# A change to a kernel

A Trainium2 kernel in raw Bass. Each change is traced through the code before it is run; then its result is given, and at the end why.

## The inputs

From the reference program:

~~~python
D_MODEL = 2048
BATCH = 1
SEQ = 256
DEPTH = 1
HEAD_DIM = 128
DIL_GROUPS = ((128, 1), (512, 4), (2048, 16))
HEADS_PER_DIL_GROUP = 4
N_HEADS_A = HEADS_PER_DIL_GROUP * len(DIL_GROUPS)
N_HEADS_B = 4
WIDTH_A = N_HEADS_A * HEAD_DIM
WIDTH_B = N_HEADS_B * HEAD_DIM
A_OUT = HEADS_PER_DIL_GROUP * HEAD_DIM
D_IN = 3 * WIDTH_A + 3 * WIDTH_B + 2 * D_MODEL
D_FF = 5632
CONV_WIDTH = 3
PLE_DIM = 256
BLOCK = 128
RMS_EPS = 1e-6
ALIBI_MAX = 8.0
N_Q_HEADS = 16
N_KV_HEADS = 2
HEAD_DIM_2 = 64
Q_PER_KV = N_Q_HEADS // N_KV_HEADS
WINDOW = 128
ATTN_WIDTH = N_Q_HEADS * HEAD_DIM_2
KV_WIDTH = N_KV_HEADS * HEAD_DIM_2
SSM_GROUP = 16
SSM_GROUPS = 32
SSM_WIDTH = SSM_GROUP * SSM_GROUPS
SSM_STATE = 64
DT_MIN = 0.001
DT_MAX = 0.1
IN_COLS = ATTN_WIDTH + 2 * KV_WIDTH + SSM_WIDTH + 2 * D_MODEL
NEG_BIG = -1e30
_drawn_inputs = setup_inputs
def setup_inputs(seed=0):
    out = dict(first_inputs(seed))
    for name, value in second_inputs(seed + 1).items():
        if name != "x":
            out[name + "_2"] = value
    return out
def setup_inputs(seed=0):
    import zlib
    import numpy as np
    out = dict(_drawn_inputs(seed))
    spreads = {}
    factors = {'conv_b': 6.741,
     'attn_norm_g_2': 8.0,
     'b_in_2': 8.0,
     'attn_sinks_2': 8.0,
     'ssm_a_re_2': 64.0,
     'ssm_a_im_2': 64.0,
     'ssm_log_dt_2': 64.0,
     'ssm_b_re_2': 64.0,
     'ssm_b_im_2': 64.0,
     'ssm_c_re_2': 64.0,
     'ssm_c_im_2': 64.0,
     'b_glu_2': 8.0,
     'ffn_norm_g_2': 5.733,
     'conv_b_2': 8.0,
     'final_norm_g_2': 7.775}
    for name, (base, spread) in spreads.items():
        noise = np.random.default_rng([zlib.crc32(name.encode()), seed]).standard_normal(out[name].shape)
        drawn = base * np.exp(spread * noise) if base else spread * noise
        out[name] = __import__('jax').numpy.asarray(drawn.astype(out[name].dtype))
    for name, factor in factors.items():
        out[name] = (out[name] * factor).astype(out[name].dtype)
    return out
~~~

## The kernel

This version passes the check below. Parts that the changes do not touch are left out, as marked.

~~~python
import math
from contextlib import ExitStack
import numpy as np
import concourse.bass as bass
from concourse import mybir
F32 = mybir.dt.float32
F32R = mybir.dt.float32r
I32 = mybir.dt.int32
ALU = mybir.AluOpType
ACT = mybir.ActivationFunctionType
AX = mybir.AxisListType
P = 128
TOK = 256
D = 2048
DT = D // P
FF = 5632
FT = FF // P
EPS = 1e-6
NEG = -1e30
PIECE_KT = 4
GROUP = 256
RING = 4
# ... lines 23 to 46 left out
TAB = {"dist0": (0, BLK), "dist1": (BLK, BLK), "dist2": (2 * BLK, BLK), "penb": (3 * BLK, BLK),
       "distw": (4 * BLK, BLK),
       "tri": (5 * BLK, P), "ident": (5 * BLK + P, P), "ones": (5 * BLK + 2 * P, P)}
# ... lines 50 to 53 left out
for _name, _n in (("g_mix_pre", 16), ("g_mix_post", 16), ("g_ffn_pre", 16), ("g_ffn_post", 16),
                  ("attn_norm_g_2", 16), ("ffn_norm_g_2", 16), ("final_norm_g_2", 16),
                  ("conv_w", 3 * 88), ("conv_b", 88), ("conv_w_2", 3 * 44), ("conv_b_2", 44),
                  ("b_in_2", 46), ("b_glu_2", 8), ("ssm_d_2", 4), ("attn_sinks_2", 16),
                  ("ssm_a_re_2", 16), ("ssm_a_im_2", 16), ("ssm_log_dt_2", 16)):
    PAR[_name] = (_at, _n)
    _at += _n
PAR_COLS = _at
class Stage:
    def __init__(self, name, slots, bodies, x, x_ready, evac):
# ... lines 64 to 70 stand in the diff
        assert self.ppb % RING == 0
    def walk(self, first):
        crossed = self.crossed if first else ()
        return list(crossed) + [(s, j) for s, n in enumerate(self.pieces) for j in range(n) if (s, j) not in crossed]
    def through(self, i, s):
        if isinstance(i, int) and i == 0:
            return max(n for n, (at, _) in enumerate(self.walk(True)) if at == s) + 1
        return i * self.ppb + sum(self.pieces[:s + 1])
def place(stages):
    piece = group = 0
    done = {"act": 0, "dve": 0}
    owner, before, last = [], [], {}
    for st in stages:
        st.piece0, st.group0, st.evac0 = piece, group, done[st.evac]
        n = st.bodies * len(st.slots)
# ... lines 86 to 92 left out
        piece += st.bodies * st.ppb
        group += n
    for st in stages:
        st.owner, st.before = owner, before
    return piece, group
def build(nc, a, out):
    with ExitStack() as ctx:
        def sb(name, shape, dt=F32, scope=ctx):
            return scope.enter_context(nc.sbuf_tensor(name, shape, dt))
        def sem(name):
            return ctx.enter_context(nc.semaphore(name))
        hT = sb("hT", [P, DT, TOK])
# ... lines 105 to 116 left out
        w_hi = sb("w_hi", [P, RING, PIECE_KT, GROUP], F32R)
        sb("before_w_lo", [P, 32])
        w_lo = sb("w_lo", [P, RING, PIECE_KT, GROUP], F32R)
# ... lines 120 to 130 left out
        COLUMNS = (1, 6)
# ... lines 132 to 134 left out
        def param(name, j):
            return par[:, PAR[name][0] + j:PAR[name][0] + j + 1]
        def param_at(name, j):
            return par[:, bass.ds(PAR[name][0] + j, 1)]
        ident, ones, tri = table("ident"), table("ones"), table("tri")
# ... lines 140 to 153 left out
        mT, eT, tmp, sg, sq_x = over(
# ... lines 155 to 157 left out
        pooled = lambda n: n - (n > 2)
        sq_slot = lambda n, k: squares_of(n)[:, 2 * k:2 * k + 2, :]
        sq_sum = lambda n: squares_of(n)[:, 4:6, :]
# ... lines 161 to 178 left out
        bank = [ctx.enter_context(nc.psum_tensor(f"bank{i}", [P, 512], F32)) for i in range(2)]
        ps_a = [ctx.enter_context(nc.psum_tensor(f"ps_a{i}", [P, 512], F32)) for i in range(2)]
        ps_t = [ctx.enter_context(nc.psum_tensor(f"ps_t{i}", [P, 512], F32)) for i in range(2)]
        ps_o = ctx.enter_context(nc.psum_tensor("ps_o", [P, 512], F32))
        ps_n = ctx.enter_context(nc.psum_tensor("ps_n", [P, 512], F32))
# ... lines 184 to 188 left out
        hi_ready, lo_ready = sem("hi_ready"), sem("lo_ready")
        piece_used = sem("piece_used")
        evacuated = {"act": sem("evac_act"), "dve": sem("evac_dve")}
        x_hi_ready = sem("x_hi_ready")
        split_ready = sem("split_ready")
        f_ready = sem("f_ready")
        consts, halved = sem("consts"), sem("halved")
        gained = sem("gained")
        resid_ready = sem("resid_ready")
# ... lines 198 to 203 stand in the diff
        gated, gated_hi = sem("gated"), sem("gated_hi")
        biased_ready = sem("biased_ready")
        v_turned, v_kept = sem("v_turned"), sem("v_kept")
        sc_ready, sc_read, s_max = sem("sc_ready"), sem("sc_read"), sem("s_max")
        p_exp, recip_ready, p_norm = sem("p_exp"), sem("recip_ready"), sem("p_norm")
        p_turned, pt_kept = sem("p_turned"), sem("pt_kept")
# ... lines 210 to 226 left out
        stored, weighted = sem("stored"), sem("weighted")
        def cols(w, kt, x0, step, at=0):
# ... lines 229 to 233 left out
        SPLIT = {}
# ... lines 235 to 253 left out
        st_out = Stage("out", pair("w_out"), 4, act_x, main_x(SPLIT["merged"]), "act")
# ... lines 255 to 269 left out
        st_down2 = Stage("down2", quad("w_down_2", FT), 2, f_x, lambda j: (f_ready, 22 + 2 * j + 2), "dve")
        stages = [st_in, st_mix, st_rest, st_branch, st_out, st_up, st_down, st_ple, st_gate,
                  st_in2, st_in2b, st_glu, st_in2c, st_branch2, st_out2, st_up2, st_down2]
        for st in (st_up, st_gate, st_up2):
            st.crossed = CROSSED
        st_in.crossed, st_in.spare, st_in.written_out, st_in.hi_first = ACROSS, ps_a, 2, 0
        st_in.late = {11: [(0, 0)], 12: [(0, 1)], 15: [(1, 0)]}
# ... lines 277 to 292 stand in the diff
            if st.banks is not None:
                kind, n = st.banks[s % len(st.banks)]
                return (bank if kind == "bank" else ps_t)[n]
            return bank[(st.group0 + s) % 2]
        def with_epilogue(eng, st, piece, epilogue, beside=None, carried=None, carry_at=None, ahead=0, late=None):
            n = len(st.slots)
            def body(i, first):
                for at, (s, j) in enumerate(st.walk(first)):
                    if not (first and at < ahead):
                        piece(i, at, s)
                    if isinstance(i, int) and beside:
                        beside(i * st.ppb + at)
                    if first and carried:
                        at0 = min(3, st.pieces[0] - 1) if carry_at is None else carry_at
                        for n_carried, one_carried in enumerate(carried if isinstance(carried, tuple) else (carried,)):
                            if at == at0 + 3 * n_carried:
                                one_carried()
                    if isinstance(i, int) and (late or st.late):
                        for e in (late or st.late).get(i * st.ppb + at, ()) if epilogue else ():
                            epilogue(*e)
                    elif j == min(3, st.pieces[s] - 1) and epilogue and not (first and s < st.lag):
                        epilogue(i if s >= st.lag else i - 1, (s - st.lag) % n)
            bodies(eng, st, body)
            if epilogue and st.lag == 2:
                return (lambda: epilogue(st.bodies - 1, n - 2)), (lambda: epilogue(st.bodies - 1, n - 1))
            return (lambda: epilogue(st.bodies - 1, n - 1)) if epilogue else None
        def stack_u(eng, m):
            k, rows = m % STATE_RING, slice(32 * (m % STATE_BLOCK), 32 * (m % STATE_BLOCK) + 32)
            at = m // STATE_BLOCK % 2
            for j, half in enumerate((u_hi, u_lo, u_hi)):
                eng.dma_start(u_stack[32 * j:32 * j + 32, k, :].bitcast(F32), half[rows, at, :].bitcast(F32)).then_inc(u_landed[k], 16)
        block = ctx.enter_context(nc.Block())
        @block.sync
        def _(sp):
            sp.dma_start(par[:, 0:DT], a["params"][:, 0:DT]).then_inc(first_landed, 16)
            for st in stages:
# ... lines 329 to 359 left out
                def matrices(n):
                    for c in which(lambda c: at_chunk(c) - 3, 4, n):
                        sp.wait_ge(piece_used, st_down.piece0)
# ... lines 363 to 367 left out
                def body(i, first, st=st):
                    at_row = [col(i) if isinstance(i, int) else sp.snap(col(i)) for _, col, _, _ in st.slots]
                    for at, (s, j) in enumerate(st.walk(first)):
                        w, _, kt, _ = st.slots[s]
                        q = st.piece0 + i * st.ppb + at
                        k = at % RING
                        n = min(PIECE_KT, kt - j * PIECE_KT)
                        if not (first and st.piece0 + at < RING):
                            sp.wait_ge(lo_ready, q - RING + 1)
                            sp.sem_inc(slots_freed, 1)
                        c0 = j * PIECE_KT * GROUP
                        sp.dma_start(w_raw[:, k, 0:n, :].rearrange("p k n -> p (k n)"),
                                     w[bass.ds(at_row[s], P), c0:c0 + n * GROUP]).then_inc(raw_landed[k], 16)
                        if st is st_in2:
                            states(at)
                        if st is st_down:
                            matrices(i * st.ppb + at)
                        if st is st_in and first and 1 <= at < 4:
                            if at == 1:
                                sp.wait_ge(x_landed[0], 16)
                            sp.dma_start(hT[:, 4 * at:4 * at + 4, :], a["xT"][:, 4 * at:4 * at + 4, :]
                                         ).then_inc(x_landed[at], 16)
                        if st is st_in and first and at == 4:
                            sp.dma_start(ones, a["tables"][:, ONES_AT:]).then_inc(ones_landed, 16)
                        if st is st_in and isinstance(i, int) and i == 1 and at == 2:
                            sp.dma_start(par[:, DT:], a["params"][:, DT:]).then_inc(par_landed, 16)
                        if st is st_in and isinstance(i, int) and i == 1 and at == 5:
                            sp.dma_start(tab[:, 0:ONES_AT], a["tables"][:, 0:ONES_AT]).then_inc(tab_landed, 16)
                        if st is st_mix and at == 0:
                            sp.dma_start(pT[:, :, :], a["pT"]).then_inc(p_landed, 16)
                bodies(sp, st, body)
            for n, (t, k) in enumerate(STORES):
                if n % 2 == 0:
                    sp.wait_ge(split_ready, at + n + 1)
                    sp.dma_start(out[:, t:t + k, :], hT[:, t:t + k, :]).then_inc(stored, 16)
            sp.wait_ge(stored, 16 * len(STORES))
        @block.tensor
        def _(pe):
            def mm(o, l, r, start, stop):
                return pe.matmul(o, l, r, start=start, stop=stop, skip_group_check=True)
            def stream(st, beside=None, inside=None):
                xh, xl = st.x
                def body(i, first):
                    for at, (s, j) in enumerate(st.walk(first)):
                        _, _, kt, x0 = st.slots[s]
                        ps = bank_of(st, i, s)
                        if j == 0 and isinstance(i, int):
                            before = st.before[st.group0 + i * len(st.slots) + s]
                            if before is not None:
                                eng, n = st.owner[before]
                                pe.wait_ge(evacuated[eng], n)
                        elif j == 0:
                            behind = 2 if st.banks is None else len(st.banks)
                            pe.wait_ge(evacuated[st.evac], st.evac0 + i * len(st.slots) + s + 1 - behind)
                        q = st.piece0 + i * st.ppb + at
                        k = at % RING
                        n = min(PIECE_KT, kt - j * PIECE_KT)
                        if first and s == 0 and st.hi_first is not None:
                            pe.wait_ge(hi_ready, q + 1)
                            for t in range(n):
                                if t % 2 == 0:
                                    pe.wait_ge(x_hi_ready, st.hi_first + 2 * j + t // 2 + 1)
                                for c in range(2):
                                    mm(ps[:, c * TOK:(c + 1) * TOK], w_hi[:, k, t, c * P:(c + 1) * P],
                                       xh[:, x0 + j * PIECE_KT + t, :], j == 0 and t == 0 and c == 0, False)
                            if inside and at:
                                inside(at - 1)
                            pe.wait_ge(lo_ready, q + 1)
                            for t in range(n):
                                for c in range(2):
                                    mm(ps[:, c * TOK:(c + 1) * TOK], w_lo[:, k, t, c * P:(c + 1) * P],
                                       xh[:, x0 + j * PIECE_KT + t, :], False, False)
                            pe.wait_ge(*st.x_ready(j))
                            for t in range(n):
                                for c in range(2):
                                    last = mm(ps[:, c * TOK:(c + 1) * TOK], w_hi[:, k, t, c * P:(c + 1) * P],
                                              xl[:, x0 + j * PIECE_KT + t, :], False, j == st.pieces[s] - 1 and t == n - 1)
                            last.then_inc(piece_used, 1)
                            if beside:
                                beside(at)
                            continue
# ... lines 449 to 460 stand in the diff
                        pe.wait_ge(lo_ready, q + 1)
# ... lines 462 to 468 stand in the diff
                            beside(i * st.ppb + at)
                bodies(pe, st, body)
                if inside:
                    inside(st.ppb - 1)
            def sum_squares(n):
                if n == 0:
                    pe.wait_ge(ones_landed, 16)
                if n == 2:
                    pe.wait_ge(quarters_added, 1)
                    mm(ps_n[:, 0:TOK], ones, eT[:, 0, :], True, False)
# ... lines 479 to 492 stand in the diff
                mm(ps_n[:, 0:TOK], ones, sq_sum(n)[:, 0, :], True, False)
                mm(ps_n[:, 0:TOK], ones, sq_sum(n)[:, 1, :], False, False)
                pe.wait_ge(sq_ready, 8 * pooled(n) + 8)
                mm(ps_n[:, 0:TOK], ones, sq_slot(n, 1)[:, 0, :], False, False)
                mm(ps_n[:, 0:TOK], ones, sq_slot(n, 1)[:, 1, :], False, True).then_inc(sum_ready, 1)
            def spread_columns(n):
                pe.wait_ge(factors_ready, COLUMNS.index(n) + 1)
                for t in range(2):
                    last = mm(ps_n[:, TOK + t * P:TOK + (t + 1) * P], col[:, t:t + 1].to_broadcast([P, P]), ident, t == 0, t == 1)
                last.then_inc(spread, 1)
            def idle(n):
                for _ in range(n):
                    mm(ps_o[:, 0:TOK], ones, table("distw")[:, 0:TOK], True, True)
            def sums_beside(n):
                return lambda piece: sum_squares(n) if piece == {0: 7, 2: 9, 5: 3}[n] else None
            def turn_values(n):
# ... lines 509 to 511 left out
                for t in range(4):
                    last = pe.transpose(ps_t[n % 2][:, t * P:(t + 1) * P],
                                        proj1[:, tile + t // 2, (t % 2) * P:(t % 2) * P + P], ident)
                last.then_inc(v_turned, 1)
            def mixer_1(n):
                if n == 4:
                    pe.wait_ge(evacuated["dve"], st_mix.evac0)
# ... lines 519 to 553 left out
                for h in which(lambda h: at_stick(h) + 6, HEADS_B, n):
# ... lines 555 to 561 left out
                    mm(ps_o[:, P:TOK], v[:, P:TOK], t_b[:, TOK:BLK], False, True).then_inc(ob_ready, 1)
                for h in which(at_stick, HEADS_B, n):
# ... lines 564 to 567 left out
                    mm(ps_a[0][:, TOK:BLK], k[:, P:TOK], q[:, P:TOK], False, True).then_inc(zb_ready, 1)
                for h in which(lambda h: at_stick(h) + 4, HEADS_B, n):
# ... lines 570 to 574 left out
                    mm(ps_t[0][:, TOK:BLK], tri, sp_b[:, TOK:BLK], False, True).then_inc(cum_ready, 1)
            def mixer_2(n):
                if n == 3:
                    sum_squares(4)
                for m in which(at_input, STATE_TILES, n):
# ... lines 580 to 586 left out
                    mm(ps_a[m % 2][:, TOK:], b_rows[0:96, ring, P:], u, False, True).then_inc(v_ready, 1)
                for m in which(lambda m: at_state(m) + 6, STATE_TILES, n):
# ... lines 589 to 595 left out
                    mm(ps_o[:, 0:TOK], cz[:, k, 1, :], xs[:, m % 2, 1, :], False, k == 3).then_inc(x_used, 1)
# ... lines 597 to 601 left out
                for h in which(at_head, HEADS_2, n):
# ... lines 603 to 607 left out
                    j, half = h // (HEADS_2 // KV_2), h % 2
                    q, k = proj2[:, Q2 + h // 2, :], kpad[:, j, half, :]
                    mm(ps_t[0][:, 0:P], q[:, 0:P], k[:, 0:P], True, True)
                    mm(ps_t[0][:, P:BLK], q[:, P:TOK], k, False, True).then_inc(sc_ready, 1)
                for h in which(lambda h: at_head(h) + 5, HEADS_2, n):
                    pe.wait_ge(p_norm, 8 + h + 1)
                    for b in range(3):
                        last = pe.transpose(ps_t[1][:, b * P:(b + 1) * P], s2_buf[:, h % 2, b * P:(b + 1) * P], ident)
                    last.then_inc(p_turned, 1)
                for h in which(lambda h: at_head(h) + 7, HEADS_2, n):
                    j, half = h // (HEADS_2 // KV_2), h % 2
# ... lines 619 to 621 left out
                    if half == 0 and h:
                        pe.wait_ge(o_kept, 8 + h // 2)
                    mm(ps_n[:, 0:P], vpad[:, j, half, 0, :], pT2_buf[:, 0:P], half == 0, half == 1)
                    mm(ps_n[:, P:TOK], vpad[:, j, half, 0, :], pT2_buf[:, P:2 * P], False, False)
                    last = mm(ps_n[:, P:TOK], vpad[:, j, half, 1, :], pT2_buf[:, 2 * P:BLK], False, half == 1)
                    if half:
                        last.then_inc(o_ready, 1)
            pe.wait_ge(zeros, 1)
            for _ in range(12):
                mm(ps_n[:, 0:TOK], rstd[:, 0:P], rstd[:, :], True, True)
            stream(st_in, sums_beside(0))
            pe.wait_ge(tab_landed, 16)
            stream(st_mix, None, mixer_1)
            stream(st_rest)
# ... lines 636 to 644 stand in the diff
            stream(st_gate)
            stream(st_in2, None, mixer_2)
            stream(st_in2b)
            stream(st_glu)
            stream(st_in2c)
            stream(st_branch2)
# ... lines 651 to 659 stand in the diff
            def hi(st):
                def piece(i, j, s):
                    q = st.piece0 + i * st.ppb + j
                    k = j % RING
                    n = min(PIECE_KT, st.slots[s][2])
                    act.wait_ge(raw_landed[k], 16 * (st.piece0 // RING + j // RING + 1) + i * (16 * st.ppb // RING))
                    if not (isinstance(i, int) and q < RING):
                        act.wait_ge(piece_used, q - RING + 1)
                    act.activation(w_hi[:, k, 0:n, :], w_raw[:, k, 0:n, :], ACT.Copy).then_inc(hi_ready, 1)
                return piece
            def ahead(st, pieces):
                for at in pieces:
                    hi(st)(0, at, st.walk(True)[at][0])
            def stream(st, epilogue=None, beside=None, carried=None, carry_at=None, ahead=0, late=None):
                return with_epilogue(act, st, hi(st), epilogue, beside, carried, carry_at, ahead, late)
            def whole(st, i, s):
                act.wait_ge(piece_used, st.piece0 + st.through(i, s))
            def square(n, j, k, src):
                if not (n == 0 and isinstance(j, int) and j < 2):
                    act.wait_ge(sq_used, 8 * pooled(n) + j - 1)
                act.activation(sq_slot(n, k), src, ACT.Square).then_inc(sq_ready, 1)
            def copy_to(st, dst, norm=None):
                def ep(i, s):
                    whole(st, i, s)
                    pair = i * len(st.slots) + s
                    ps = bank_of(st, i, s)[:, :].rearrange("p (c t) -> p c t", c=2)
                    if norm is not None:
                        square(norm, pair, s % 2, ps)
                    act.activation(dst[:, bass.ds(2 * pair, 2), :], ps, ACT.Copy).then_inc(evacuated["act"], 1)
# ... lines 689 to 695 left out
            def root(n):
                act.wait_ge(sum_ready, n + 1)
                if n in COLUMNS:
                    act.activation(col, ps_n[:, 0:2], ACT.Sqrt, bias=eps[:, 0:1], scale=1.0 / D).then_inc(std_ready, 1)
                    return
                act.activation(rstd[:, :], ps_n[:, 0:TOK], ACT.Sqrt, bias=eps[:, 0:1],
                               scale=1.0 / D).then_inc(std_ready, 1)
            def round_up(n, c):
# ... lines 704 to 711 left out
                if n in (4, 5):
                    act.wait_ge(piece_used, st.piece0 - 3 + c)
                elif n:
                    act.wait_ge(piece_used, (st_down if n == 3 else st).piece0)
                if gain is None:
                    act.activation(act_hi[:, 4 * c:4 * c + 4, :], hT[:, 4 * c:4 * c + 4, :], ACT.Copy).then_inc(x_hi_ready, 2)
# ... lines 718 to 734 left out
            def open_gates(st):
                def ep(i, s):
# ... lines 737 to 739 left out
                    act.wait_ge(evacuated["dve"], st_mix.evac0 + n + 1)
                    x = proj1[:, bass.ds(QB + 2 * n, 2), :]
                    act.activation(x, x, ACT.Tanh, scale=0.5).then_inc(gates_open, 1)
                return ep
            def round_gated(st):
                def ep(i, s):
# ... lines 746 to 749 left out
                    act.activation(act_hi[:, bass.ds(2 * pair, 2), :], proj1[:, bass.ds(GATE_A + 2 * pair, 2), :],
                                   ACT.Copy, scale=0.5).then_inc(gated_hi, 1)
                return ep
            def add_bias(st):
                def ep(i, s):
                    tile = ORDER_2[{st_in2: 0, st_in2b: 20, st_in2c: 21}[st] + s]
                    gate = tile >= GATE_AT
                    act.wait_ge(evacuated["dve"], st.evac0 + s + 1)
# ... lines 758 to 765 left out
            def mixer_1(n):
                scale = 1.0 / math.sqrt(P)
                for p in which(lambda p: LEAD + 4 + p // 2 if p < 6 else at_stick(0) + LEAD - 1, 8, n):
                    tile = (VA + 2 * p) if p < HEADS_A // 2 else VB + 2 * p - HEADS_A
                    act.wait_ge(v_turned, p + 1)
                    act.activation(proj1[:, tile:tile + 2, :], ps_t[p % 2][:, :].rearrange("p (c t) -> p c t", c=2),
                                   ACT.Copy).then_inc(v_kept, 1)
# ... lines 773 to 778 left out
                for u in which(lambda u: at_unit(u) + LEAD + 3, 8, n):
                    k = 3 * P * (u % 2 + 1)
                    act.wait_ge(recip_ready, u + 1)
                    act.activation(s_buf[:, u % 2, 0:k], s_buf[:, u % 2, 0:k], ACT.Copy,
                                   scale=small[:, 24 + u % 2:25 + u % 2]).then_inc(p_norm, 1)
                for u in which(lambda u: at_unit(u) + LEAD + 5, 8, n):
# ... lines 785 to 788 left out
                    act.activation(pT_buf[:, 0:min(k, 512)], ps_t[0][:, 0:min(k, 512)], ACT.Copy).then_inc(pt_kept, 1)
                for u in which(lambda u: at_unit(u) + LEAD + 7, 8, n):
                    act.wait_ge(o_ready, u + 1)
                    act.activation(proj1[:, QA + u // 2, (u % 2) * P:(u % 2) * P + P], ps_o[:, 0:P],
                                   ACT.Copy).then_inc(o_kept, 1)
                for h in which(lambda h: at_stick(h) + LEAD + 6, HEADS_B, n):
                    act.wait_ge(ob_ready, h + 1)
                    act.activation(proj1[:, QB + h, :], ps_o[:, 0:TOK], ACT.Copy).then_inc(ob_kept, 1)
# ... lines 797 to 804 left out
            def mixer_2(n, last_ple):
# ... lines 806 to 814 left out
                if n in (10, 30):
# ... lines 816 to 820 left out
                    act.activation(u_hi[:, :, :], proj2[:, U2 + 2 * pair:U2 + 2 * pair + 2, :], ACT.Copy).then_inc(u_rounded, 1)
# ... lines 822 to 834 left out
                for h in which(lambda h: at_head(h) + LEAD + 6, HEADS_2, n):
                    act.wait_ge(p_turned, 8 + h + 1)
                    act.activation(pT2_buf, ps_t[1][:, 0:BLK], ACT.Copy).then_inc(pt_kept, 1)
                for h in which(lambda h: at_head(h) + LEAD + 3, HEADS_2, n):
# ... lines 839 to 841 left out
                    act.activation(b[:, P:BLK], b[:, P:BLK], ACT.Copy, scale=small2[:, o + 11:o + 12]).then_inc(p_norm, 1)
                for h in which(lambda h: at_head(h) + LEAD + 8, HEADS_2, n):
                    if h % 2:
                        act.wait_ge(o_ready, 8 + h // 2 + 1)
                        act.activation(proj2[:, Q2 + h // 2, :], ps_n[:, 0:TOK], ACT.Copy).then_inc(o_kept, 1)
            def gelu_gate(st, base, func):
                def ep(i, s):
                    if s % 2 == 0:
                        return
                    i = i * (len(st.slots) // 2) + s // 2
                    act.wait_ge(evacuated["dve"], st.evac0 + 2 * i + 1)
                    if not (isinstance(i, int) and base + i == 0):
# ... lines 854 to 856 left out
            act.dma_start(hT[:, 0:4, :], a["xT"][:, 0:4, :]).then_inc(x_landed[0], 16)
# ... lines 858 to 860 left out
            act.wait_ge(par_landed, 16)
            last = stream(st_mix, open_gates(st_mix), mixer_1)
            last = stream(st_rest, open_gates(st_rest), None, last)
            stream(st_branch, round_gated(st_branch), None, last)
            def last_gated(piece):
                if piece == 1:
                    round_gated(st_branch)(st_branch.bodies, 0)
# ... lines 868 to 874 stand in the diff
            round_up(2, 1)
            def beside_up(piece):
                if piece in (5, 7):
                    round_up(2, (piece - 1) // 2)
                if piece in (7, 8):
                    for c in (2 * piece - 14, 2 * piece - 13):
                        x = slice(4 * c, 4 * c + 4)
                        act.activation(eT[:, x, :], hT[:, x, :], ACT.Square).then_inc(quarter_squared, 1)
# ... lines 883 to 885 left out
            def scan_tables(n):
                for c in which(at_chunk, 4, n):
# ... lines 888 to 890 left out
                    act.activation(b_new[0:96, :, :], b_raw[0:96, :, :], ACT.Copy).then_inc(b_rounded, 1)
# ... lines 892 to 897 left out
                for m in which(at_store, STATE_TILES, n):
                    act.wait_ge(rot_ready, m + 1)
                    act.activation(rot_new[:, m % 2, NEG_SIN, :], rot_new[:, m % 2, SIN, :], ACT.Copy,
                                   scale=-1.0).then_inc(negated, 1)
# ... lines 902 to 917 left out
            def ple(i, s):
# ... lines 919 to 922 left out
                act.activation(sg[:, :, :], bank_of(st_gate, i, s)[:, :].rearrange("p (c t) -> p c t", c=2),
                               ACT.Sigmoid).then_inc(evacuated["act"], 1)
# ... lines 925 to 937 left out
            def glu(i, s):
                whole(st_glu, i, s)
                dst, func = (glu_v, ACT.Identity) if s < 2 else (glu_g, ACT.Sigmoid)
                for c in range(2):
                    last = act.activation(dst[:, 2 * (s % 2) + c, :],
                                          bank_of(st_glu, i, s)[:, c * TOK:(c + 1) * TOK],
                                          func, bias=param("b_glu_2", 2 * s + c))
                last.then_inc(evacuated["act"], 1)
# ... lines 946 to 948 left out
            last = stream(st_out2, square_residual(st_out2, 5, evacuated["dve"], st_out2.evac0))
            last = stream(st_up2, gelu_gate(st_up2, 22, ACT.Gelu), norm_beside(5), last)
            square_6 = square_residual(st_down2, 6, evacuated["dve"], st_down2.evac0)
            def square_and_weigh(i, s):
                square_6(i, s)
                act.drain()
                pair = i * len(st_down2.slots) + s
                for c in range(2):
                    h = hT[:, bass.ds(2 * pair + c, 1), :]
                    last = act.activation(h, h, ACT.Copy, scale=param_at("final_norm_g_2", 2 * pair + c))
# ... lines 959 to 965 stand in the diff
                    act.wait_ge(split_ready, sum_split + n + 1)
                    act.dma_start(out[:, t:t + k, :], hT[:, t:t + k, :]).then_inc(stored, 16)
        @block.vector
        def _(dve):
            def lo(st):
                def piece(i, j, s):
                    q = st.piece0 + i * st.ppb + j
                    k = j % RING
                    n = min(PIECE_KT, st.slots[s][2])
                    dve.wait_ge(hi_ready, q + 1)
                    dve.tensor_tensor(w_lo[:, k, 0:n, :], w_raw[:, k, 0:n, :], w_hi[:, k, 0:n, :].bitcast(F32),
                                      ALU.subtract).then_inc(lo_ready, 1)
                return piece
            def ahead(st, pieces):
                for at in pieces:
                    lo(st)(0, at, st.walk(True)[at][0])
            def stream(st, epilogue=None, beside=None, carried=None, carry_at=None, ahead=0):
                return with_epilogue(dve, st, lo(st), epilogue, beside, carried, carry_at, ahead)
            def whole(st, i, s):
                dve.wait_ge(piece_used, st.piece0 + st.through(i, s))
# ... lines 986 to 989 left out
            def root(n):
                dve.wait_ge(std_ready, n + 1)
                if n in COLUMNS:
                    dve.reciprocal(col, col).then_inc(factors_ready, 1)
                    dve.wait_ge(spread, COLUMNS.index(n) + 1)
# ... lines 995 to 1019 left out
            def normed(src, n, c, parts=1):
                k = 4 // parts
                over = (rstd[:, :] if n else ps_n[:, TOK:]).unsqueeze(1).to_broadcast([P, k, TOK])
                for at in range(0, 4, k):
# ... lines 1024 to 1027 left out
                    dve.tensor_tensor(hT[:, x, :], hT[:, x, :], t, ALU.add).then_inc(resid_ready, k // 2)
            def scaled_to(st, dst, pair0=0):
                def ep(i, s):
                    whole(st, i, s)
                    t = (pair0 + i * len(st.slots) + s) * 2
                    dve.tensor_tensor(dst[:, bass.ds(t, 2), :],
                                      bank_of(st, i, s)[:, :].rearrange("p (c t) -> p c t", c=2),
                                      over_tokens, ALU.mult).then_inc(evacuated["dve"], 1)
                return ep
            def mixer_1(n):
                scale = 1.0 / math.sqrt(P)
                for u in which(lambda u: at_unit(u) + LEAD, 8, n):
# ... lines 1040 to 1056 left out
                    dve.tensor_scalar(small[:, 8 + u % 2:9 + u % 2], m, -scale, None, ALU.mult).then_inc(s_max, 1)
# ... lines 1058 to 1067 left out
                for h in which(lambda h: at_stick(h) + LEAD + 2, HEADS_B, n):
                    dve.wait_ge(zb_log, h + 1)
                    dve.scalar_tensor_tensor(out=sp_b[:, :], in0=z_b[:, :], scalar=0.0, in1=l_b[:, :],
                                             op0=ALU.max, op1=ALU.add).then_inc(sp_ready, 1)
                for h in which(lambda h: at_stick(h) + LEAD + 4, HEADS_B, n):
                    dve.wait_ge(cum_ready, h + 1)
                    dve.tensor_tensor(lw_b[:, :], z_b[:, :], ps_t[0][:, 0:BLK], ALU.subtract).then_inc(lw_ready, 1)
            MAG, ZR, ZI, NZR, NZI, POW = 1, 5, 6, 7, 8, 14
# ... lines 1076 to 1164 left out
            def output_matrices(step):
# ... lines 1166 to 1176 left out
                if step == 2:
                    dve.drain()
                    dve.tensor_tensor(c_new[:, :, 0, :], c_new[:, :, 0, :], c_re, ALU.add)
                    dve.tensor_tensor(c_new[:, :, 1, :], c_new[:, :, 1, :], c_im, ALU.add).then_inc(c_scaled, 1)
            def turn_tables(half):
# ... lines 1182 to 1187 left out
                for e in (2 * half, 2 * half + 1):
                    d = 1 << e
                    pc, ps = (ssm[:, POW + 2 * e + i:POW + 2 * e + i + 9:8, :].unsqueeze(3)
# ... lines 1191 to 1204 left out
            def mixer_2(n):
# ... lines 1206 to 1220 left out
                for b in which(lambda b: at_state(STATE_BLOCK * b + 3) + LEAD + 6, 4, n):
                    dve.wait_ge(x_used, STATE_BLOCK * b + 4)
                    u = proj2[:, U2 + b, :]
                    dve.scalar_tensor_tensor(out=u, in0=u, scalar=param("ssm_d_2", b), in1=ps_o[:, 0:TOK],
                                             op0=ALU.mult, op1=ALU.add).then_inc(y_kept, 1)
# ... lines 1226 to 1234 left out
                if n == at_head(0) - 1:
                    dve.wait_ge(v_turned, 9)
                    dve.tensor_copy(vtok, ps_t[0][:, 0:TOK].rearrange("p (k c) -> p k c", k=2)).then_inc(pad_ready, 1)
# ... lines 1238 to 1244 left out
                for h in which(lambda h: at_head(h) + LEAD, HEADS_2, n):
# ... lines 1246 to 1251 left out
                    dve.scalar_tensor_tensor(out=b, in0=table("distw"), scalar=-slope * HD_2 ** 0.5, in1=ps_t[0][:, 0:BLK],
                                             op0=ALU.mult, op1=ALU.add).then_inc(sc_read, 1)
# ... lines 1254 to 1293 left out
            def gated_sum(st, proj, gate0, gate1, open_gate, opened):
                n_pair = len(st.slots) // 2
                def ep(i, s):
# ... lines 1297 to 1300 left out
                    ps = bank_of(st, i, s)[:, :].rearrange("p (c t) -> p c t", c=2)
                    g0, g1 = proj[:, bass.ds(gate0 + t, 2), :], proj[:, bass.ds(gate1 + t, 2), :]
                    g = g1 if s % 2 else g0
                    dve.scalar_tensor_tensor(out=g, in0=g, scalar=1.0, in1=ps, op0=ALU.add, op1=ALU.mult
                                             ).then_inc(evacuated["dve"], 1)
# ... lines 1306 to 1317 left out
            def gated_sum_1(i, s):
# ... lines 1319 to 1323 left out
                ps = bank_of(st, i, s)[:, :].rearrange("p (c t) -> p c t", c=2)
                g0, g1 = (proj1[:, bass.ds(gate + 2 * pair, 2), :] for gate in (GATE_A, GATE_B))
                g = g1 if s % 2 else g0
                dve.scalar_tensor_tensor(out=g, in0=g, scalar=1.0, in1=ps, op0=ALU.add, op1=ALU.mult
                                         ).then_inc(evacuated["dve"], 1)
                if s % 2:
                    dve.drain()
                    dve.tensor_tensor(g0, g0, g1, ALU.add).then_inc(gated, 1)
# ... lines 1332 to 1351 left out
            def scaled_pairs(st, at):
                def ep(i, s):
                    whole(st, i, s)
                    t = ORDER_2[at + s]
                    dve.tensor_tensor(proj2[:, t:t + 2, :], bank_of(st, i, s)[:, :].rearrange("p (c t) -> p c t", c=2),
                                      over_tokens, ALU.mult).then_inc(evacuated["dve"], 1)
                return ep
            def ffn(st, base, w, b, tiles, value_conv):
                def ep(i, s):
                    whole(st, i, s)
                    ps = bank_of(st, i, s)
# ... lines 1363 to 1367 left out
                    if s == 0:
                        conv(gate_y, ps, w, b, 2 * i, tiles).then_inc(evacuated["dve"], 1)
                        return
                    if value_conv:
                        conv(val_y, ps, w, b, 2 * i + FT, tiles).then_inc(evacuated["dve"], 1)
# ... lines 1373 to 1375 left out
                    else:
                        dve.tensor_tensor(val_y[:, :, :], pair, over_tokens, ALU.mult).then_inc(evacuated["dve"], 1)
# ... lines 1378 to 1383 left out
            def add_to_residual(st):
                def ep(i, s):
                    whole(st, i, s)
                    h = hT[:, bass.ds((i * len(st.slots) + s) * 2, 2), :]
                    dve.tensor_tensor(h, h, bank_of(st, i, s)[:, :].rearrange("p (c t) -> p c t", c=2),
                                      ALU.add).then_inc(evacuated["dve"], 1)
                return ep
            def ple(i, s):
                n = i * 2 + s
                dve.wait_ge(evacuated["act"], st_gate.evac0 + n + 1)
# ... lines 1394 to 1396 left out
                dve.tensor_tensor(h, h, sg[:, :, :], ALU.add).then_inc(ple_used, 1)
# ... lines 1398 to 1429 left out
            def beside_up(piece):
# ... lines 1431 to 1442 left out
                if piece == 9:
                    dve.tensor_tensor(eT[:, 0:4, :], eT[:, 0:4, :], eT[:, 8:12, :], ALU.add)
                    dve.drain()
                    dve.tensor_tensor(eT[:, 0:2, :], eT[:, 0:2, :], eT[:, 2:4, :], ALU.add).then_inc(quarters_added, 1)
# ... lines 1447 to 1503 left out
            def gate_glu(piece):
                if piece == 2:
                    dve.wait_ge(evacuated["act"], st_glu.evac0 + 4)
# ... lines 1507 to 1511 left out
            last_out = stream(st_out2, add_to_residual(st_out2), None, last, 0)
            def up_beside(piece):
                if piece < 4:
                    round_off(5, piece)
                if piece == 2:
                    last_out()
                    dve.drain()
# ... lines 1519 to 1526 stand in the diff
                h = hT[:, t:t + k, :]
                dve.tensor_tensor(h, h, ps_n[:, TOK:].unsqueeze(1).to_broadcast([P, k, TOK]), ALU.mult).then_inc(split_ready, 1)
        @block.gpsimd
        def _(pool):
            def add_squares(n, then=None):
                for j in range(7):
                    pool.wait_ge(sq_ready, 8 * pooled(n) + j + 1)
                    if j == 0:
# ... lines 1535 to 1541 stand in the diff
                    then(7)
                pool.wait_ge(sum_ready, n + 1)
                pool.sem_inc(sq_used, 1)
            def rotations(n):
                if n == 0:
                    pool.wait_ge(turns_ready, 1)
                    pool.wait_ge(b_kept, 64)
# ... lines 1549 to 1560 left out
                pool.tensor_tensor(s, s, t[:, COS, :], ALU.add).then_inc(rot_ready, 1)
# ... lines 1562 to 1569 left out
            def add_gained(n, src, gain, st, beside=None):
                def scale(j):
                    pool.wait_ge(evacuated["act"], st.evac0 + j + 1)
# ... lines 1573 to 1580 left out
            def turned(j):
                first, end = {2: (0, 5), 3: (5, 10), 4: (10, 16)}.get(j, (0, 0))
# ... lines 1583 to 1655 left out
~~~

## The check

Each version is built for the chip and then run in the instruction-level simulator with its race detector on. The run must end, and the outputs must be finite and agree with the reference within bounds. A version can fail by a data race, a semaphore race, a deadlock, NaN or inf, wrong values, a read of memory that it has not written, or a refusal by the build. The simulator fills memory that was never written with NaN and refuses most reads of bytes that still belong to an earlier tile. The race detector takes semaphore waits and drains, with what follows from them, as order. Queue order serves between TensorE's matmuls and transposes, except in the row-tile case below; on another engine it does not order a compute instruction's write after an earlier compute instruction's read, whatever the distance. It also counts as data races, when nothing orders them, two engines on one PSUM bank and 32-partition quadrant, reads included; two matmuls from different row tiles of one tiling mode into one bank and quadrant; and two Pool instructions in which different Q7 cores both read or both write the same 16 partitions, the cores being counted from each operand's start partition. A wait on an engine's compute instruction covers its earlier compute instructions. Most reads of SBUF or PSUM bytes last written under another tensor's name are refused, padding included.

## Change 1, to the kernel above

~~~diff
--- before.py
+++ after.py
@@ -64,7 +64,7 @@
         self.name, self.slots, self.bodies = name, slots, bodies
         self.x, self.x_ready, self.evac = x, x_ready, evac
         self.crossed, self.spare, self.late, self.hi_first = (), None, {}, None
-        self.written_out = 1
+        self.written_out, self.left_first = 1, 0
         self.banks, self.lag = None, 1
         self.pieces = [-(-kt // PIECE_KT) for _, _, kt, _ in slots]
         self.ppb = sum(self.pieces)
@@ -198,6 +198,7 @@
         sq_ready, sq_used = sem("sq_ready"), sem("sq_used")
         sum_ready, std_ready = sem("sum_ready"), sem("std_ready")
         factors_ready, spread = sem("factors_ready"), sem("spread")
+        left_ready, left_added, left_squared = sem("left_ready"), sem("left_added"), sem("left_squared")
         quarter_squared, quarters_added = sem("quarter_squared"), sem("quarters_added")
         gate_act = sem("gate_act")
         gates_open = sem("gates_open")
@@ -277,16 +278,20 @@
         st_up.crossed, st_up.spare, st_up.hi_first = ACROSS, ps_a, 8
         st_up.late = {13: [(0, 0)], 15: [(0, 1)]}
         st_down.written_out = 2
+        st_out.left_first = st_down2.left_first = 1
         st_ple.written_out, st_ple.late = 2, {g + 3: [(g // 4, g % 4)] for g in range(5)}
         st_gate.crossed, st_gate.spare, st_gate.written_out, st_gate.hi_first = ACROSS, ps_t, 2, 16
         st_in2.crossed, st_in2.spare, st_in2.hi_first = ACROSS, ps_t, 24
         place(stages)
         def bodies(eng, st, body):
+            end = st.bodies - st.left_first
             for i in range(st.written_out):
                 body(i, i == 0)
-            if st.bodies > st.written_out:
-                with eng.Fori(st.written_out, st.bodies) as i:
+            if end > st.written_out:
+                with eng.Fori(st.written_out, end) as i:
                     body(i, False)
+            if st.left_first:
+                body(end, False)
         def bank_of(st, i, s):
             if st.spare and isinstance(i, int) and i == 0 and s < 2:
                 return st.spare[s]
@@ -449,12 +454,27 @@
                         if first and s == 0 and st.x_ready:
                             pe.wait_ge(*st.x_ready(j))
                         pe.wait_ge(hi_ready, q + 1)
+                        apart = bool(st.left_first) and isinstance(i, int) and i == st.bodies - 1 and s == len(st.slots) - 1
+                        half = [ps[:, 0:TOK], (ps_t[1] if apart else ps)[:, TOK:]]
+                        if apart and j == st.pieces[s] - 1:
+                            pe.wait_ge(lo_ready, q + 1)
+                            for c in range(2):
+                                o = half[c]
+                                for t in range(n):
+                                    x = x0 + j * PIECE_KT + t
+                                    mm(o, w_hi[:, k, t, c * P:(c + 1) * P], xh[:, x, :], False, False)
+                                    mm(o, w_hi[:, k, t, c * P:(c + 1) * P], xl[:, x, :], False, False)
+                                for t in range(n):
+                                    x = x0 + j * PIECE_KT + t
+                                    last = mm(o, w_lo[:, k, t, c * P:(c + 1) * P], xh[:, x, :], False, t == n - 1)
+                                last.then_inc(piece_used if c else left_ready, 1)
+                            continue
                         for t in range(n):
                             x = x0 + j * PIECE_KT + t
                             for c in range(2):
-                                o = ps[:, c * TOK:(c + 1) * TOK]
+                                o = half[c]
                                 w = w_hi[:, k, t, c * P:(c + 1) * P]
-                                mm(o, w, xh[:, x, :], j == 0 and t == 0 and c == 0, False)
+                                mm(o, w, xh[:, x, :], j == 0 and t == 0 and (c == 0 or apart), False)
                                 mm(o, w, xl[:, x, :], False, False)
                         if inside and at:
                             inside(at - 1)
@@ -462,7 +482,7 @@
                         for t in range(n):
                             x = x0 + j * PIECE_KT + t
                             for c in range(2):
-                                last = mm(ps[:, c * TOK:(c + 1) * TOK], w_lo[:, k, t, c * P:(c + 1) * P],
+                                last = mm(half[c], w_lo[:, k, t, c * P:(c + 1) * P],
                                           xh[:, x, :], False, j == st.pieces[s] - 1 and t == n - 1)
                         last.then_inc(piece_used, 1)
                         if isinstance(i, int) and beside:
@@ -479,14 +499,16 @@
                     mm(ps_n[:, 0:TOK], ones, eT[:, 1, :], False, True).then_inc(sum_ready, 1)
                     return
                 if n in COLUMNS:
-                    for k in range(4):
+                    for k in range(3):
                         if k == 0:
                             pe.wait_ge(sq_used, 8 * pooled(n) + 7)
+                        if k == 1:
+                            pe.wait_ge(left_squared, COLUMNS.index(n) + 1)
                         if k == 2:
                             pe.wait_ge(sq_ready, 8 * pooled(n) + 8)
-                        sq = sq_sum(n)[:, k, :] if k < 2 else sq_slot(n, 1)[:, k - 2, :]
+                        sq = sq_slot(n, 1)[:, k - 1, :] if k else sq_sum(n)[:, 0, :]
                         for t in range(2):
-                            last = mm(ps_n[:, t:t + 1], sq[:, t * P:(t + 1) * P], ones[:, 0:1], k == 0 and t == 0, k == 3)
+                            last = mm(ps_n[:, t:t + 1], sq[:, t * P:(t + 1) * P], ones[:, 0:1], k == 0 and t == 0, k == 2)
                     last.then_inc(sum_ready, 1)
                     return
                 pe.wait_ge(sq_used, 8 * pooled(n) + 7)
@@ -636,9 +658,9 @@
             stream(st_branch)
             stream(st_out)
             sum_squares(1)
-            idle(2)
+            idle(1)
             spread_columns(1)
-            idle(4)
+            idle(5)
             stream(st_up, sums_beside(2))
             stream(st_down)
             stream(st_ple, lambda piece: sum_squares(3) if piece == 0 else None)
@@ -651,9 +673,8 @@
             stream(st_out2)
             stream(st_up2, sums_beside(5))
             stream(st_down2)
-            idle(2)
             sum_squares(6)
-            idle(3)
+            idle(1)
             spread_columns(6)
         @block.scalar
         def _(act):
@@ -868,7 +889,15 @@
             last = stream(st_out, copy_to(st_out, mT, 1), last_gated)
             act.preload_act_table(ACT.Sqrt)
             ahead(st_up, range(3))
-            last()
+            end = st_out.bodies - 1
+            ps = bank_of(st_out, end, 1)
+            act.wait_ge(left_ready, 1)
+            act.wait_ge(sq_used, 8 * pooled(1) + 6)
+            act.activation(sq_slot(1, 1)[:, 0, :], ps[:, 0:TOK], ACT.Square).then_inc(left_squared, 1)
+            whole(st_out, end, 1)
+            act.activation(sq_slot(1, 1)[:, 1, :], ps_t[1][:, TOK:], ACT.Square).then_inc(sq_ready, 1)
+            act.activation(mT[:, 14, :], ps[:, 0:TOK], ACT.Copy)
+            act.activation(mT[:, 15, :], ps_t[1][:, TOK:], ACT.Copy).then_inc(evacuated["act"], 1)
             root(1)
             ahead(st_up, (3,))
             round_up(2, 0)
@@ -959,7 +988,15 @@
                 last.then_inc(weighted, 1)
             last = stream(st_down2, square_and_weigh, None, last)
             act.preload_act_table(ACT.Sqrt)
-            last()
+            act.wait_ge(sq_used, 8 * pooled(6) + 6)
+            act.wait_ge(left_added, 1)
+            act.activation(sq_slot(6, 1)[:, 0, :], hT[:, 14, :], ACT.Square).then_inc(left_squared, 1)
+            act.wait_ge(evacuated["dve"], st_down2.evac0 + 8)
+            act.activation(sq_slot(6, 1)[:, 1, :], hT[:, 15, :], ACT.Square).then_inc(sq_ready, 1)
+            act.drain()
+            for t in (14, 15):
+                last = act.activation(hT[:, t, :], hT[:, t, :], ACT.Copy, scale=param("final_norm_g_2", t))
+            last.then_inc(weighted, 1)
             root(6)
             for n, (t, k) in enumerate(STORES):
                 if n % 2:
@@ -1519,8 +1556,13 @@
                 if piece == 7:
                     root(5)
             last = stream(st_up2, ffn(st_up2, 22, "conv_w_2", "conv_b_2", FT, False), up_beside)
-            last = stream(st_down2, add_to_residual(st_down2), None, last)
-            last()
+            stream(st_down2, add_to_residual(st_down2), None, last)
+            end = st_down2.bodies - 1
+            ps = bank_of(st_down2, end, 3)
+            dve.wait_ge(left_ready, 2)
+            dve.tensor_tensor(hT[:, 14, :], hT[:, 14, :], ps[:, 0:TOK], ALU.add).then_inc(left_added, 1)
+            whole(st_down2, end, 3)
+            dve.tensor_tensor(hT[:, 15, :], hT[:, 15, :], ps_t[1][:, TOK:], ALU.add).then_inc(evacuated["dve"], 1)
             root(6)
             for t, k in STORES:
                 dve.wait_ge(weighted, (t + k + 1) // 2)
@@ -1535,7 +1577,11 @@
                         pool.tensor_copy(sq_sum(n), sq_slot(n, 0)).then_inc(sq_used, 1)
                     else:
                         pool.wait_ge(sq_used, 8 * pooled(n) + j)
-                        pool.tensor_tensor(sq_sum(n), sq_sum(n), sq_slot(n, j % 2), ALU.add).then_inc(sq_used, 1)
+                        last = pool.tensor_tensor(sq_sum(n), sq_sum(n), sq_slot(n, j % 2), ALU.add)
+                        if j == 6 and n in COLUMNS:
+                            pool.drain()
+                            last = pool.tensor_tensor(sq_sum(n)[:, 0, :], sq_sum(n)[:, 0, :], sq_sum(n)[:, 1, :], ALU.add)
+                        last.then_inc(sq_used, 1)
                     if then:
                         then(j)
                 if then:
~~~

### Trace

1. The hunks in order.
   - `Stage`: a new `left_first`, default 0.
   - Three new semaphores: `left_ready`, `left_added`, `left_squared`.
   - `st_out` and `st_down2` get `left_first = 1`. `bodies` peels the last body out of the loop, with an integer index.
   - PE `stream`: in the last slot of the last body the right half goes to `ps_t[1][:, TOK:]`. The last piece is computed half by half, giving `left_ready`, then `piece_used`.
   - `sum_squares` for `COLUMNS` goes from four pairs of matmuls to three: `sq_sum[:,0]`, then `sq_slot(n,1)` tiles 0 and 1.
   - `idle` counts change.
   - ScalarE: both `last()` calls are replaced by two-half code.
   - VectorE: the last residual add is split in two.
   - Pool: at j = 6 for n in (1, 6), a drain and a fold of `sq_sum` tile 1 into tile 0.

2. Loop peeling. `st_out` has 4 bodies and one written out, so `end = 3`: body 0, loop 1..2, then `body(3, False)`. `st_down2` has 2 bodies, so `end = 1`: `1 > 1` is false, no loop is made, and body 0 is followed by body 1. The other stages have `end = st.bodies` as before. Every body runs once, and on every engine that streams, since all streams go through `bodies`.

3. Does an integer index wake a branch that was symbolic before? In `with_epilogue`, `beside(i * st.ppb + at)` now runs for body 3 of `st_out`. On ScalarE that is `last_gated`, which acts only on piece 1, and the argument is at least 3·ppb. `st.late` is empty for both stages, so the `elif` still applies: s=0 gives epilogue (2,1) and s=1 gives (3,0). `carried` needs `first`. In `hi`, `q < RING` is false this far on, so both waits remain. `through(3, s)` gives 3·ppb plus the prefix, as the symbolic form would.

4. On PE, an integer index with j == 0 takes `st.before[st.group0 + i * len(st.slots) + s]`. The lines that fill `owner` and `before` are left out. Their index is global over groups, and `place` advances `group` by `st.bodies * len(st.slots)`. The printed code gives no sign of a short list. Stages with `written_out = 2` already index a later body this way.

5. Accumulation in the peeled slot. At j=0, t=0, `c == 0 or apart` sets start for both halves: once on the left in `ps`, once on the right in `ps_t[1]`. These are different banks, so neither start clears the other's bits. The `xl` matmul and later pieces add. Middle pieces use `half[c]` for both w_hi and w_lo. The last piece waits `hi_ready` and `lo_ready` q+1, then does all three products for c=0 and then c=1, each with start False. All terms are present once: hi·xh, hi·xl, lo·xh. The `continue` skips `inside` and `beside`, but `stream(st_out)` and `stream(st_down2)` pass neither.

6. Who else holds `ps_t[1]`? In the first half of the program it is read by ScalarE for turned values in `mixer_1`, as `ps_t[p % 2]`. That runs beside `st_mix`. Before `st_out`'s body 3, PE waits on later `evacuated["act"]` counts of `st_out`, and a wait on an engine's compute instruction covers its earlier compute instructions. VectorE evacuations before it are covered through the waits on its later work.
   In the second half, `mixer_2` reads `ps_t[1]` with `pt_kept` and `o_kept` behind it. `st_down2` starts each piece of body 0 slot 0 only after `f_ready`, which reaches 44 at j = 10, so all gate and value evacuations of `st_up2` have happened.

7. Who takes `ps_t[1]` after `st_out`? `st_up` does, in its slot 3, and later `st_gate` uses it as spare. ScalarE's last read of it is `mT[:, 15, :]`, which carries the `evacuated["act"]` increment. PE is ordered after it by `spread_columns(1)`, which waits on `factors_ready` behind ScalarE's `root(1)`, before `st_up` and long before `st_gate`. Closed.

8. Bank conflict at the early read? After `left_ready`, PE writes only `ps_t[1]`, then `ps_n` and `ps_o`. ScalarE (or VectorE in `st_down2`) reads `ps[:, 0:TOK]` in another bank. `st_up` begins in `ps_a`. The right half is read only after `whole`, which is `piece_used` of the last piece, issued at c=1. The Trainium skill's PSUM page makes same bank and quadrant by two engines the hazard. Here the banks are separate whenever the engines overlap.

9. Squares for n=1, `pooled` 1. Slot 1 was last read by Pool at j=5, whose increment brings `sq_used` to 14. ScalarE waits 8+6 = 14 before writing tile 0. Pool at j=6 needs `sq_ready` 15, supplied by pair 6 in slot 0, and `sq_used` 14. It adds slot 0, drains, folds tile 1 into tile 0, and makes `sq_used` 15. The drain orders the fold after the add; both are on all 128 partitions from start 0, so the Q7 cores match. PE waits 15, then `left_squared` 1, then `sq_ready` 16 (the eighth, from the second square). Total = folded seven pairs + tile 0 + tile 1, so no square is lost or doubled.

10. For n=6, `pooled` is 5: waits 46, 47, `left_squared` 2, `sq_ready` 48. `COLUMNS.index(6) + 1` is 2, matching ScalarE's second increment. Flags: start at k=0, t=0 only, stop at k=2; column 1 of `ps_n` finds its bit cleared by that start and overwrites. Correct.

11. Could the earlier `ahead(st_up, range(3))` block on the new tail? Piece at=2 needs `piece_used` up to the third of the final four pieces of `st_out`; `ahead(st_up, (3,))` comes after `root(1)`. No cycle.

12. `st_down2` tail. VectorE waits `left_ready` 2: one from `st_out`, one from `st_down2`, both PE in order, so no ambiguity. It adds tile 14, gives `left_added`, waits `whole(…, 3)`, adds tile 15 and gives the eighth evacuation. ScalarE waits `left_added` 1 and squares 14; waits `evac0 + 8` and squares 15; drains, then scales tiles 14 and 15 in place. The drain covers its own read before write. `weighted` receives 7 from the epilogues and 1 here, making 8, and the largest VectorE wait is `(16 + 1) // 2` = 8.

13. Could VectorE's wait on `left_ready` starve PE of the last `w_lo`? `piece` is issued for every position in the stream before the tail code, so `lo_ready` for the last piece is already given.

14. Operands: ScalarE and VectorE touch PSUM in fp32, VectorE with one PSUM input per instruction. `mT` tiles 14 and 15 are exactly pair 7. The new Pool instruction uses only SBUF. The name `ps` in the engine functions is rebound locally inside the epilogues that use it. Fewer `idle` matmuls remove no semaphore.

15. The riskiest access is the unguarded first write to `ps_t[1]`. It closes on the waits on later evacuations and on `f_ready`. Semaphore totals, accumulation flags and buffer reuse all balance, with only the `place` lines unseen. The forecast is that the version passes.

Verdict before the run: it passes the check (chance of passing: 87 in 100).

### Result

The version passed the check. It also gave the right result on a Trainium2 chip.

## Why change 1 passed

A near version failed with a data race:

~~~text
PsumBankConflict: PSUM bank conflict (core 0): Activation READ(bank1) and the earlier PE WRITE(bank1) both use PSUM bank 1, partitions 0-31, and nothing orders them: the earlier instruction is PE instruction #5164 and engine Activation is only synchronized with PE instructions through #5152.
Prior Instruction I-6450 :  PE Matmult out=[dt.float32@bank1_set+256:[[512, 128], [1, 256]]] in=[dt.float32r@act_hi_set+3840:[[4096, 128], [1, 256]], dt.float32r@w_lo_set+3968:[[4096, 128], [1, 128]]] start_tensor_calc=False stop_tensor_calc=True tile_size=(128, 128) tile_position=(0, 0)  update:S[piece_used]++1
[cut]
~~~

From that version to this one (the hunks that bear on the fault; 3 others are left out):

~~~diff
--- before.py
+++ after.py
@@ -455,8 +455,10 @@
                             pe.wait_ge(*st.x_ready(j))
                         pe.wait_ge(hi_ready, q + 1)
-                        if st.left_first and isinstance(i, int) and i == st.bodies - 1 and (s, j) == (len(st.slots) - 1, st.pieces[s] - 1):
+                        apart = bool(st.left_first) and isinstance(i, int) and i == st.bodies - 1 and s == len(st.slots) - 1
+                        half = [ps[:, 0:TOK], (ps_t[1] if apart else ps)[:, TOK:]]
+                        if apart and j == st.pieces[s] - 1:
                             pe.wait_ge(lo_ready, q + 1)
                             for c in range(2):
-                                o = ps[:, c * TOK:(c + 1) * TOK]
+                                o = half[c]
                                 for t in range(n):
                                     x = x0 + j * PIECE_KT + t
@@ -894,6 +896,7 @@
             act.activation(sq_slot(1, 1)[:, 0, :], ps[:, 0:TOK], ACT.Square).then_inc(left_squared, 1)
             whole(st_out, end, 1)
-            act.activation(sq_slot(1, 1)[:, 1, :], ps[:, TOK:], ACT.Square).then_inc(sq_ready, 1)
-            act.activation(mT[:, 14:16, :], ps[:, :].rearrange("p (c t) -> p c t", c=2), ACT.Copy).then_inc(evacuated["act"], 1)
+            act.activation(sq_slot(1, 1)[:, 1, :], ps_t[1][:, TOK:], ACT.Square).then_inc(sq_ready, 1)
+            act.activation(mT[:, 14, :], ps[:, 0:TOK], ACT.Copy)
+            act.activation(mT[:, 15, :], ps_t[1][:, TOK:], ACT.Copy).then_inc(evacuated["act"], 1)
             root(1)
             ahead(st_up, (3,))
~~~

The easiest place to break is the early read. ScalarE squares `ps[:, 0:TOK]` after `act.wait_ge(left_ready, 1)` while PE still computes the right half. What keeps it right is `half = [ps[:, 0:TOK], (ps_t[1] if apart else ps)[:, TOK:]]`: PE's remaining writes go to another bank.

The near version wrote both halves to `ps[:, c * TOK:(c + 1) * TOK]`. Its message names a PE write at `bank1_set+256`, fed by `w_lo` and incrementing `piece_used`. That is the last matmul of c=1, with n=4. ScalarE was synchronized through #5152, and 5164 − 5152 = 12. The c=1 half issues 8 `w_hi` and 4 `w_lo` matmuls, also 12, so #5152 is the matmul that carries `left_ready`. The reader is therefore likely the first Square, issued before `whole(st_out, end, 1)`.

The rule comes from the message and the check: two engines on one PSUM bank and quadrant conflict even on disjoint columns. The Trainium skill's PSUM page agrees, calling it `PSUM_COLLISION`. The right half is now read from `ps_t[1][:, TOK:]`, only after `whole`.

The trace in hindsight. The forecast was right. Step 8 decided it: left half read in one bank, right half written in `ps_t[1]`. The near run confirms that hazard.

Step 15 is false in "with only the `place` lines unseen": lines of the mixers and most stage definitions are left out too. It also ranks the first write to `ps_t[1]` above the early read, where the near version actually failed.

Steps 4, 6 and 7 rested partly on left-out lines: the `owner`/`before` tables, parts of the mixers and the banks of `st_up`. Step 7's closure is printed: `spread_columns(1)` waits on `factors_ready`, which follows `std_ready` from `root(1)`, issued after the `mT` copies. The pass settles the doubt on `before` for the simulator; the stated chip run gave the right result.

To carry over. When a change lets another engine read half of a PSUM accumulator early, check that the producer's remaining matmuls write a different bank; disjoint columns of one bank and quadrant still conflict.
